# A change to a kernel

A Trainium2 kernel in raw Bass. Each change is traced through the code before it is run; then its result is given, and at the end why.

## The inputs

From the reference program:

~~~python
D_MODEL = 1024
BATCH = 1
SEQ = 256
DEPTH = 2
HEAD_DIM = 64
ROPE_DIM = HEAD_DIM // 4
ROPE_THETA = 500000.0
NORM_EPS = 1e-6
Q_BLOCK = 128
D_FF = 4 * D_MODEL
A_HEADS = 8
A_NOPE = HEAD_DIM - ROPE_DIM
A_KV_RANK = 256
IDX_HEADS = 8
IDX_DIM = 64
TOPK_MAX = 256
B_HEADS = 8
C_HEADS = 16
C_KV_GROUPS = 2
C_HPG = C_HEADS // C_KV_GROUPS
CMP_LEN = 32
CMP_STRIDE = 16
CMP_HIDDEN = 2 * HEAD_DIM
SEL_LEN = 64
SEL_N_MAX = 16
WINDOW = 512
N_BRANCH = 3
FORCE_SCORE = 1e4
AB_WIDTHS = (A_HEADS * HEAD_DIM, A_KV_RANK, ROPE_DIM, IDX_HEADS * IDX_DIM, IDX_DIM, IDX_HEADS,
             B_HEADS * HEAD_DIM, B_HEADS * HEAD_DIM, B_HEADS * HEAD_DIM, B_HEADS)
AB_IN = sum(AB_WIDTHS)
C_WIDTHS = (C_HEADS * HEAD_DIM,) + (C_KV_GROUPS * HEAD_DIM,) * 6 + (C_HEADS * N_BRANCH,)
C_IN = sum(C_WIDTHS)
MIX_WIDTH_AB = (A_HEADS + B_HEADS) * HEAD_DIM
MIX_WIDTH_C = C_HEADS * HEAD_DIM
N_EVEN = (DEPTH + 1) // 2
N_ODD = DEPTH // 2
DEPTH_2 = 1
N_MIXERS = 2
EXPAND = 2
EPS = 1e-6
def setup_inputs(seed=0):
    out = dict(first_inputs(seed))
    for name, value in second_inputs(seed + 1).items():
        if name != "x":
            out[name + "_2"] = value
    return out
def setup_inputs(seed=0):
    import zlib
    import numpy as np
    out = dict(_drawn_inputs(seed))
    spreads = {}
    factors = {'a_kv_norm': 8.0,
     'a_kidx_norm': 3.246,
     'c_b_gate': 4.165,
     'c_pe_k': 21.963,
     'c_pe_v': 8.0,
     'l0_norm_g_2': 3.899,
     'l0_q_norm_g_2': 8.0,
     'l0_k_norm_g_2': 8.0,
     'l0_lam_q1_2': 8.0,
     'l0_lam_k1_2': 8.0,
     'l0_lam_q2_2': 32.544,
     'l0_lam_k2_2': 26.04,
     'l0_head_norm_g_2': 23.799}
    for name, (base, spread) in spreads.items():
        noise = np.random.default_rng([zlib.crc32(name.encode()), seed]).standard_normal(out[name].shape)
        drawn = base * np.exp(spread * noise) if base else spread * noise
        out[name] = __import__('jax').numpy.asarray(drawn.astype(out[name].dtype))
    for name, factor in factors.items():
        out[name] = (out[name] * factor).astype(out[name].dtype)
    return out
~~~

## The kernel

This version passes the check below. Parts that the changes do not touch are left out, as marked.

~~~python
from contextlib import ExitStack
import numpy as np
import concourse.bass as bass
from concourse import mybir
F32 = mybir.dt.float32
F32R = mybir.dt.float32r
ALU = mybir.AluOpType
ACT = mybir.ActivationFunctionType
AX = mybir.AxisListType
P = 128
SEQ = 256
T = SEQ // P
# ... lines 13 to 43 left out
STEPS = 4
HPS = L_HEADS // STEPS
# ... lines 46 to 68 left out
UPS = 20
U_P = U_L + UPS - 4
UNITS = U_L + UPS * STEPS
TPP, PASSES = 10, 3
assert UPS % RAW == UPS % SPLIT == 0 and 2 * TPP == UPS and TPP * PASSES == FT - 2
# ... lines 74 to 77 left out
H_END = H_F + 4 * (STEPS - 1)
KEYS = P + SEQ
def l_unit(s):
    return U_L if s == 0 else U_P + UPS * (s - 1)
# ... lines 82 to 143 left out
    i, before = step
    return at(before * per + n, i, per)
def program(nc, x, stream, consts_d, cols_d, rows_d, sel_d, out):
    with ExitStack() as ctx:
# ... lines 148 to 234 left out
        l_squared, l_sums, l_rsqrt, l_normed = (sem(f"l_{n}") for n in ("squared", "sums", "rsqrt", "normed"))
# ... lines 236 to 333 left out
        def act_split(act, u, i=None):
            act.wait_ge(landed[u % RAW], at(16 * (u // RAW + 1), i, 16 * UPS // RAW))
            if u >= SPLIT:
                act.wait_ge(w_used, at(u - SPLIT + 1, i, UPS))
            nc.scalar.activation(wh[:, u % SPLIT, :], raw[:, u % RAW, :], ACT.Copy).then_inc(w_hi, 1)
        def dve_split(dve, u, i=None):
            dve.wait_ge(w_hi, at(u + 1, i, UPS))
# ... lines 341 to 380 left out
        def evac(eng, g, u_end, t, dst, scale, w, i=None, view=None):
            eng.wait_ge(w_used, at(u_end, i, UPS))
# ... lines 383 to 430 left out
        def z_out(z, n, dst, scale=None, bank=None):
            bank = pair[z % 2] if bank is None else bank
            d, s = dst.rearrange("p c s -> p (c s)"), bank[:, 0:n * SEQ]
            if z % 2 == 0:
                ins = nc.scalar.activation(d, s, ACT.Copy, scale=1.0 if scale is None else scale)
            elif scale is None:
                ins = nc.vector.tensor_copy(d, s)
            else:
                ins = nc.vector.tensor_scalar(d, s, scale, None, ALU.mult)
            ins.then_inc((z_act, z_dve)[z % 2], 1)
        def z_free(eng, z):
            if z >= 2:
                eng.wait_ge((z_act, z_dve)[z % 2], z // 2)
        fl = sml[:, 16:32].rearrange("p (t h) -> p t h", t=T)
        fe = sml[:, 32:48].rearrange("p (t h) -> p t h", t=T)
        lsg = sml[:, 48:64].rearrange("p (t h) -> p t h", t=T)
        wix = sml[:, 64:80].rearrange("p (t h) -> p t h", t=T)
        gate = sml[:, 96:192]
        gate_t = gate.rearrange("p (t b c) -> p t b c", t=T, b=3)
        vaf = va[:, :, :].rearrange("p t d -> p (t d)")
        xw = vaf[:, 0:2 * NJ * CG * N_CMP]
        xw_split = xhl[:, KD:KD + 4, :, :].rearrange("p c a s -> p (c a s)")
        xw_h = xw_split[:, 0:2 * NJ * CG * N_CMP]
        xw_l = xw_split[:, 2 * NJ * CG * N_CMP:4 * NJ * CG * N_CMP]
        pc = vaf[:, 0:T * C_HEADS * N_CMP]
        pct = vaf[0:HPG * N_CMP, 512:1024]
        vcb = ka[:, :, :, :].rearrange("p t h d -> p (t h d)")[0:HPG * N_CMP, 0:HPG * HD]
        kct = sml[:, 310:310 + CG * N_CMP]
        gx, gy = hr[0:CG * N_CMP, 0, :], hr[0:CG * N_CMP, 1, :]
        gk = sml[:, 450:480]
        gvr = hq[:, 0, 0:HPG * N_CMP]
        cmx = sml[:, 480:480 + T * C_HEADS]
        qss3, qrs3 = (sml[:, c:c + 32].rearrange("p (t h) -> p t h", t=T) for c in (208, 240))
        def spare(j):
            return (QK[:, 8 + 4 * j:12 + 4 * j, :].rearrange("p c s -> p (c s)")
                    .rearrange("p (t d) -> p t d", t=T))
        neg_lam, gain_col = sml[:, 303:304], col[:, G_HN:G_HN + 1]
        def o_ss(hd):
            return sml[:, 272 + 2 * hd:274 + 2 * hd]
        def o_eps(hd):
            return sml[:, 200 + 2 * hd:202 + 2 * hd]
        def o_rs(hd):
            return sml[:, 280 + 2 * hd:282 + 2 * hd]
        def tab(hd):
            return va[:, hd % 2, 0:KEYS]
        def prob(hd, a):
            return pr[:, a, :] if hd % 2 == 0 else o_tok[:, a, 512:512 + KEYS]
        def wt(hd):
# ... lines 479 to 494 stand in the diff
        STEPS_C = C_HEADS
        def c_keys(g):
            return QK[:, B_PAD + 2 * g:B_PAD + 2 * g + 2, :]
        FLOOR = -1e20
        def c_bank(st, t):
            return (pair, acc)[t][st % 2][:, 0:2 * (t + 1) * P]
        def c_pt(st, a):
            return (pt, pt2)[st % 2][:, a, :]
        def c_mix(st):
            return hr[:, st % 2, :].rearrange("p (a t d) -> p a t d", a=2, t=T)
        def c_stat(tile, st):
            return tile[:, 2 * st:2 * st + 2, :]
        WAKE = 12
        opening = (pair[0], pair[1], ptp, misc)
        @block.sync
        def _(sp):
            for t in range(T):
                nc.sync.dma_start(h[:, t, :], x[t]).then_inc(x_in, 16)
            def load(r, u):
                nc.sync.dma_start(raw[:, r, :], stream[u]).then_inc(landed[r], 16)
            for r in range(RAW):
                load(r, r)
            nc.sync.dma_start(cst[:, P:], consts_d[:, P:]).then_inc(c_in, 16)
            nc.sync.dma_start(sel_stage, sel_d).then_inc(sel_in, 16)
            nc.sync.dma_start(row[:, :], rows_d).then_inc(c_in, 16)
            with sp.Fori(0, UNITS // RAW - 1) as lap:
                for r in range(RAW):
                    sp.wait_ge(w_lo, lap * RAW + (r + 1))
                    load(r, lap * RAW + (r + RAW))
            for u in range(UNITS // RAW * RAW, UNITS):
                sp.wait_ge(w_lo, u - RAW + 1)
                load(u % RAW, u)
            for half in range(2):
                hs = slice(half * 512, (half + 1) * 512)
                for t in range(T):
                    sp.wait_ge(h_done, H_END - 3 + 2 * half + t)
                    nc.sync.dma_start(out[t][:, hs], h[:, t, hs]).then_inc(stored, 16)
            sp.wait_ge(stored, 2 * 16 * T)
        @block.tensor
        def _(pe):
            mm = nc.tensor.matmul
            def blocks(z0, blks, js, ready):
                for j in js:
                    ready(j)
                    z_free(pe, z0 + j)
                    pe_turn_z(pe, z0 + j, blks[2 * j:2 * j + 2])
            def keep_clock(bank, n):
                for _ in range(n):
# ... lines 543 to 553 left out
            def mlp(f0, u0, b, h0, next_b, next_h0):
                def up(f, u, i=None, blocks_k=range(KD)):
                    if blocks_k[0] == 0:
                        pe.wait_ge(w_lo, at(u + 1, i, UPS))
# ... lines 558 to 578 left out
                def down_ready(f, u, i=None):
                    pe.wait_ge(w_lo, at(u + 1, i, UPS))
# ... lines 581 to 919 left out
            mlp(FT, U_M1, 5, H_M0, 6, H_C)
            E0 = left(G_L)
            turns = {"weights": 0, "outputs": 0}
            def need(signal, n):
                if n > 0:
                    pe.wait_ge(signal, n)
            def ptp_free():
                need(l_w_out, turns["weights"])
                need(l_o_lo, turns["outputs"])
            def l_scores(s, hd):
                if hd == 0:
                    pe.wait_ge(z_act, z_count(s, 2))
                    pe.wait_ge(z_dve, z_count(s, 3))
                for a in range(2):
                    need(masked, 8 * s + 2 * hd + a - 1)
                    pe_scores(2 * hd + a, hd, 4 + hd, a)
            def l_turn_weights(s, hd):
                pe.wait_ge(l_weights, HPS * s + hd + 1)
                ptp_free()
                pe_turn_p(wt(hd)).then_inc(l_w_turned, 1)
                turns["weights"] += 1
            def l_mix(s, hd):
                pe.wait_ge(l_w_out, HPS * s + hd + 1)
                need(l_o_done, HPS * s + hd)
                if hd == 0:
                    pe.wait_ge(ev_act, E0 + 4 * s + 3)
                    pe.wait_ge(ev_dve, E0 + 4 * s + 3)
                v0 = 2 * GW + VDIM * hd
                pe_pv(misc, pt[:, hd % 2, :], lambda c: Y[:, c, v0:v0 + VDIM], VDIM).then_inc(l_pv_done, 1)
            def l_turn_output(s, hd):
                pe.wait_ge(l_o_done, HPS * s + hd + 1)
                if s < FAST:
                    ptp_free()
                elif hd > 0:
                    pe.wait_ge(masked, 8 * s + 8)
                    need(l_o_lo, HPS * s + (hd - 1 if hd == 3 else 0))
                for t in range(T):
                    last = nc.tensor.transpose(o_bank(s, hd)[:, t * P:(t + 1) * P],
                                               o_tok[:, t, hd * VDIM:(hd + 1) * VDIM], ident)
                last.then_inc(l_o_turned, 1)
                turns["outputs"] += s < FAST
            def l_turn_heads(s, j0):
                pe.wait_ge(l_normed, 2 * s + j0 // 2 + 1)
                if j0 == 0:
                    need(masked, 8 * s)
                else:
                    pe.wait_ge(z_act, z_count(s, 0))
                    pe.wait_ge(z_dve, z_count(s, 1))
# ... lines 968 to 982 stand in the diff
                    l_scores(FAST, (12, 14, 16, 17).index(u))
                if u == 14:
                    l_turn_weights(FAST, 0)
                if u == 15:
                    l_mix(FAST, 0)
                if u == 16:
                    l_turn_weights(FAST, 1)
                if u == 18:
                    l_mix(FAST, 1)
                    l_turn_output(FAST, 0)
                    l_turn_weights(FAST, 2)
            def behind(s, u):
# ... lines 995 to 1001 stand in the diff
                    attend_fast(u)
            def project(s):
                for j in range(4):
                    def free(j=j):
                        if j > 1:
                            pe.wait_ge(ev_act, E0 + 4 * s + j - 1)
                            pe.wait_ge(ev_dve, E0 + 4 * s + j - 1)
                        elif s == 1:
                            pe.wait_ge(ev_act, E0 + j + 3)
                            pe.wait_ge(ev_dve, E0 + j + 3)
                        elif s > 1:
                            pe.wait_ge(h_done, H_F + 4 * (s - 2) + 2 * j + 2)
                    pe_group(pe, j, l_unit(s) + 4 * j, 4, GW, free=free, block_b=6 if s == 0 and j == 0 else None,
                             after=lambda uu, j=j: behind(s, 4 * j + uu))
            def output(s):
                for half in range(2):
                    def free(half=half):
                        pe.wait_ge(ev_act, E0 + 4 * (s + 1) + half + 3)
                        pe.wait_ge(ev_dve, E0 + 4 * (s + 1) + half + 3)
                    pe_group(pe, half, l_unit(s + 1) + 16 + 2 * half, 2, GW, k0=o_block(s, 0), free=free,
                             ready=lambda uu: pe.wait_ge(l_o_lo, HPS * s + 2 * uu + 2), close=s + 1 < FAST,
                             after=lambda uu, half=half: behind(s + 1, 16 + 2 * half + uu))
            def last_output(hd, half):
                u = U_LAST + hd
                if half == 0:
                    pe.wait_ge(w_lo, u + 1)
                    pe.wait_ge(l_o_lo, HPS * FAST + hd + 1)
                k, ws = o_block(FAST, hd), slice(half * GW, (half + 1) * GW)
                for t in range(T):
                    ts = slice(t * P, (t + 1) * P)
                    last = mm3(acc[2 * half + t][:, :], xh[:, k, ts], xl[:, k, ts], wh[:, u % SPLIT, ws],
                               wl[:, u % SPLIT, ws], False, hd == HPS - 1)
                last.then_inc((l_half, w_used)[half], 1)
            project(0)
            for s in range(1, STEPS):
                project(s)
                output(s - 1)
            last_output(0, 0)
            l_mix(FAST, 2)
            l_turn_output(FAST, 1)
            last_output(0, 1)
            l_turn_weights(FAST, 3)
            last_output(1, 0)
            l_mix(FAST, 3)
            l_turn_output(FAST, 2)
            last_output(1, 1)
            last_output(2, 0)
            l_turn_output(FAST, 3)
# ... lines 1050 to 1053 left out
        def _(act):
# ... lines 1055 to 1090 left out
            def mlp(f0, u0, n, next_b, next_gain):
                def cross(f, u_end, i=None):
                    act.wait_ge(w_used, at(u_end, i, UPS))
# ... lines 1094 to 1097 left out
                def high(f, u_free, i=None):
                    act.wait_ge(sqr_done, at(f0 + f + 1, i, TPP))
                    act.wait_ge(w_used, at(u_free, i, UPS))
# ... lines 1101 to 1261 left out
                    evac(act, G_C + 3, U_CQ2 + 4, 0, Y[:, 0, CQ + GW:CQ + 2 * GW], rr(N_A1), GW)
                if it == 4:
                    act.wait_ge(z_turned, Z_C + 4)
                    z_out(Z_C + 3, 2, QK[:, 4:6, :], SCALE, acc[2])
                if it == 8:
                    act.wait_ge(dve_mid, 3)
                    s_.activation(pc[:, :], pc[:, :], ACT.Exp).then_inc(act_prep, 1)
                if it == 11:
                    for t in range(T):
                        act.wait_ge(pe_prep, 7 + t)
                        s_.activation(o_tok[:, t, 512:1024], acc[2 + t][:, :], ACT.Copy).then_inc(o_seeded, 1)
            output_and_turn(U_CO, 5, G_MLP1)
            mlp(FT, U_M1, N_M1, 6, G_L0)
            act.wait_ge(h_done, H_M1)
            act_sumsq(act, N_F, apart=True)
            for u in range(2):
                act_turn_block(act, 6, G_L0, (2 + u,))
                split(U_L + u + LEAD)
            for u in range(2, AHEAD):
                split(U_L + u + LEAD)
            E0 = left(G_L)
            def l_exponentials(s, hd):
                for a in range(2):
                    m = 2 * hd + a
                    act.wait_ge(negated, 8 * s + m + 1)
                    if HPS * s + hd >= 2:
                        act.wait_ge(l_weights, HPS * s + hd - 1)
                    for t, k0, nk in TK:
                        last = s_.activation(prob(hd, a)[:, k0:k0 + nk], sm[:, a, k0:k0 + nk], ACT.Exp,
                                             bias=nb[:, m, t:t + 1], scale=L_SCALE, accum_out=su[:, m, t:t + 1])
                    last.then_inc(exped, 1)
            def l_squares(s, hd):
                act.wait_ge(l_pv_done, HPS * s + hd + 1)
                for t in range(T):
                    o0 = t * VDIM
                    last = s_.activation(hr[:, hd % 2, o0:o0 + VDIM], misc[:, o0:o0 + VDIM], ACT.Square,
                                         accum_out=o_ss(hd)[:, t:t + 1])
                last.then_inc(l_o_squared, 1)
            def l_output_high(s, hd):
                act.wait_ge(l_o_turned, HPS * s + hd + 1)
                s_.activation(xh[:, o_block(s, hd), :], o_bank(s, hd), ACT.Copy, scale=gain_col).then_inc(l_o_hi, 1)
            def l_table_of(s, hd):
                if 2 * hd + 8 * s > 2:
                    act.wait_ge(masked, 8 * s + 2 * hd - 2)
                c = C_SLOPE + HPS * s + hd
                s_.activation(tab(hd), dist, ACT.Copy, scale=cst[:, c:c + 1]).then_inc(l_table, 1)
            def l_copy(s, hd):
                n = HPS * s + hd + 1
                act.wait_ge(l_w_turned, n)
# ... lines 1311 to 1328 stand in the diff
                if u == 16:
                    l_squares(FAST, 0)
                if u == 19:
                    l_output_high(FAST, 0)
                    l_squares(FAST, 1)
                if u in (9, 10, 14, 16):
                    l_table_of(FAST, (9, 10, 14, 16).index(u))
            def attend_fast_late(u):
                if u in (13, 15, 17, 18):
                    l_exponentials(FAST, (13, 15, 17, 18).index(u))
            def project(s, u):
                if u in (3, 7, 13, 15):
                    j = (3, 7, 13, 15).index(u)
                    if s > 0 and j == 2:
                        act.wait_ge(l_pv_done, HPS * s)
                    if s > 0 and j == 3:
                        act.wait_ge(l_o_done, HPS * s)
                    evac(act, j, l_unit(s) + 4 * j + 4, 0, Y[:, 0, j * GW:(j + 1) * GW], rr(N_L), GW)
                if u in (4, 8):
                    j = (4, 8).index(u)
# ... lines 1349 to 1356 stand in the diff
                    s_.activation(spare(2), Y[:, :, 3 * GW:4 * GW], ACT.Tanh, scale=0.5).then_inc(l_z_tanh, 1)
                for k, v in enumerate(z_turn_at(s)):
                    if u == v + 1:
                        j = 2 * k
# ... lines 1361 to 1366 stand in the diff
                    act.wait_ge(rstd_done, 6)
# ... lines 1368 to 1375 stand in the diff
                    if s == FAST:
                        attend_fast_late(u)
            split(UNITS - 1)
            l_copy(FAST, 3)
            l_squares(FAST, 2)
            l_output_high(FAST, 1)
            l_squares(FAST, 3)
            l_output_high(FAST, 2)
            l_output_high(FAST, 3)
        @block.gpsimd
        def _(pool):
            g = nc.gpsimd
            pc_ = Chain(pool, pool_c)
            g.memset(kid[:, :, :, :], 0.0)
            g.memset(decay[:].bitcast(F32), 0.0)
            g.memset(mhalf[:], -0.5)
            g.memset(mone[:], -1.0)
            g.memset(ones[:], 1.0)
            g.memset(eps[:, 0:1], EPS * HD)
            g.memset(eps[:, 1:2], EPS * VDIM)
            g.memset(zero[:].bitcast(F32), 0.0).then_inc(pool_const, 1)
            pool.wait_ge(pool_const, 1)
            def residual_rstd(n, count):
                pool.wait_ge(sq_done, count)
                pool_rsqrt(rr(n), ss(n), D, pc_.link).then_inc(rstd_done, 1)
            def mlp_rstd(n, count):
                pool.wait_ge(sq_done, count)
                pc_.link(pool_rsqrt(rr(n), ss(n), D, pc_.link))
                g.tensor_tensor(r2, rr(n), rr(n), ALU.mult).then_inc(rstd_done, 1)
            residual_rstd(N_A0, 1)
            pool.wait_ge(sel_in, 16)
            g.tensor_copy(selr[:, :, :].rearrange("p h q -> p (h q)"), sel_stage).then_inc(sel_set, 1)
            pool.wait_ge(c_in, 32)
            pool.wait_ge(ev_act, 1)
            pool.wait_ge(ev_dve, 1)
            tmp = hq[:, :, :].rearrange("p a s -> p (a s)")
            rope(g, pc_, Y[:, :, AKR:AKR + HD].unsqueeze(2), 1, tmp)
            for t in range(T):
                g.tensor_copy(ka[:, t, :, 0:ROPE], Y[:, t, AKR:AKR + ROPE].unsqueeze(1)
                              .broadcast_to([P, 8, ROPE])).then_inc(roped, 1)
            pool.wait_ge(a_stat, 1)
            pc_.link(pool_rsqrt(rr(S_CKV), ss(S_CKV), KV_RANK, pc_.link))
            pool_rsqrt(rr(S_KI), ss(S_KI), HD, pc_.link).then_inc(a_rstd, 1)
            pool.wait_ge(ev_act, left(G_QA))
            pool.wait_ge(ev_dve, left(G_QA))
            rope(g, pc_, heads_of(Y[:, :, AQI:AQI + 512], 8), 8, tmp, roped)
            pool.wait_ge(ev_act, left(G_KV))
            pool.wait_ge(ev_dve, left(G_KV))
# ... lines 1424 to 1445 left out
                                  v.unsqueeze(2).broadcast_to([P, CG, 2, HD])).then_inc(kv_doubled, 1)
            pool.wait_ge(dve_prep, 6)
            for it in range(STEPS_C + 3):
                if it == 1:
                    pool.wait_ge(ev_act, left(G_CO))
                    pool.wait_ge(ev_dve, left(G_CO))
                    rope(g, pc_, heads_of(Y[:, :, CQ + GW:CQ + 2 * GW], 8), 8, vaf[:, 512:1024], q_roped)
                if it < STEPS_C:
                    s_ = STEPS_AB + it
                    pc_.link(coefficients(s_))
                    g.tensor_tensor(c_stat(cf, s_), c_stat(rs, s_),
                                    gate_t[:, :, 1:3, it].rearrange("p t b -> p b t"), ALU.mult).then_inc(s_coef, 1)
                st = it - 3
                if st >= 0:
                    pool.wait_ge(s_scaled, STEPS_AB + st + 1)
                    if st == 8:
                        pool.wait_ge(o_seeded, 2)
                    tsum = hq[:, st % 2, 0:P].rearrange("p (t d) -> p t d", t=T)
                    pc_.link(g.tensor_tensor(tsum, c_mix(st)[:, 0], c_mix(st)[:, 1], ALU.add))
                    os = o_tok[:, :, st * HD:(st + 1) * HD]
                    g.tensor_tensor(os, os, tsum, ALU.add).then_inc(c_added, 1)
            mlp_rstd(N_M1, 4)
            pool.wait_ge(dve_prep, 14)
            g.tensor_tensor(fin2, row[:, R_FIN:R_FIN + D], row[:, R_FIN:R_FIN + D], ALU.mult).then_inc(fin_squared, 1)
            residual_rstd(N_F, 6)
            pc_.link(g.tensor_scalar(floor_l, ss(N_F), EPS / D, EPS * EPS, ALU.mult, ALU.add))
            pool.wait_ge(fin_summed, 2)
            pc_.link(g.tensor_scalar(rr(N_L), ss(N_L), 1.0 / D, 0.0, ALU.mult, ALU.add))
            pc_.link(g.tensor_tensor(rr(N_L), rr(N_L), floor_l, ALU.add))
            g.tensor_tensor(rr(N_L), rr(N_L), mhalf[:, 0:T], ALU.pow).then_inc(rstd_done, 1)
            pool.wait_ge(turned, 28)
            for t in range(T):
                g.tensor_tensor(h[:, t, :], h[:, t, :], row[:, R_FIN:R_FIN + D], ALU.mult).then_inc(h_done, 1)
            def norm(s, j):
                heads = slice(8 * j, 8 * j + 8)
                n = 4 * s + 2 * j
                pool.wait_ge(l_sums, 2 * s + j + 1)
                g.tensor_tensor(qrs3[:, :, heads], qss3[:, :, heads], eps[:, 0:1].unsqueeze(2).broadcast_to([P, T, 8]),
                                ALU.add).then_inc(l_rsqrt, 1)
                pool.wait_ge(l_rsqrt, n + 1)
                g.tensor_tensor(qrs3[:, :, heads], qrs3[:, :, heads], mhalf[:, 0:1].unsqueeze(2).broadcast_to([P, T, 8]),
                                ALU.pow).then_inc(l_rsqrt, 1)
            def rsqrt(s, hd):
                n = HPS * s + hd + 1
                pool.wait_ge(l_eps, n)
                pool.wait_ge(l_o_squared, n)
                g.tensor_tensor(o_rs(hd), o_ss(hd), o_eps(hd), ALU.add).then_inc(l_o_eps, 1)
                pool.wait_ge(l_o_eps, n)
                g.tensor_tensor(o_rs(hd), o_rs(hd), mhalf[:, 0:2], ALU.pow).then_inc(l_o_rsqrt, 1)
            norm(0, 0)
            norm(0, 1)
            for s in range(1, STEPS):
                p = s - 1
                norm(s, 0)
                rsqrt(p, 0)
                rsqrt(p, 1)
                norm(s, 1)
                rsqrt(p, 2)
                rsqrt(p, 3)
            for hd in range(HPS):
                rsqrt(FAST, hd)
        @block.vector
        def _(dve):
            v_ = nc.vector
            ch = Chain(dve, dve_c)
            def split(u, i=None):
                dve_split(dve, u, i)
            def group(g, u0, n, dst, scale, w, view=None, i=None):
                for uu in range(n):
                    split(u0 + uu + LEAD, i)
                evac(dve, g, u0 + n, 1, dst, scale, w, i, view)
            def residual_group(g, u0, n, half, i=None, ahead=True, scale=None):
                if ahead:
                    for uu in range(n):
                        split(u0 + uu + LEAD, i)
                dve.wait_ge(w_used, at(u0 + n, i, UPS))
                for t in range(T):
                    hs = h[:, t, half * 512:(half + 1) * 512]
                    if scale is None:
                        v_.tensor_tensor(hs, acc[2 * (g % 2) + t][:, :], hs, ALU.add).then_inc(h_done, 1)
                    else:
                        v_.scalar_tensor_tensor(out=hs, in0=hs, scalar=scale[:, t:t + 1], in1=acc[2 * (g % 2) + t][:, :],
                                                op0=ALU.mult, op1=ALU.add).then_inc(h_done, 1)
            def peaks(st):
                for t in range(T):
                    dve.wait_ge(s_scored, 2 * st + t + 1)
                    v_.tensor_reduce(c_stat(nb, st)[:, :, t], c_bank(st, t).rearrange("p (a k) -> p a k", a=2),
                                     AX.X, ALU.max, negate=True).then_inc(s_peaked, 1)
            def p_second(st):
                dve.wait_ge(s_turned, 2 * st + 2)
                if st >= 2:
                    dve.wait_ge(s_mixed, st - 1)
                v_.tensor_copy(c_pt(st, 1), ptp[:, 0:KEYS]).then_inc(s_copied, 1)
            def scaled(st, dst, coef):
                dve.wait_ge(s_mixed, st + 1)
                dve.wait_ge(s_coef, st + 1)
                v_.tensor_tensor(dst, misc[:, 0:2 * P].rearrange("p (a t d) -> p a t d", a=2, t=T),
                                 c_stat(coef, st).unsqueeze(3).broadcast_to([P, 2, T, HD]),
                                 ALU.mult).then_inc(s_scaled, 1)
            def output_and_turn(g, u0, b, gain, last_scaled):
                split(u0 + LEAD)
                last_scaled()
                for uu in (1, 2):
                    split(u0 + uu + LEAD)
                    dve_turn_block(dve, b - 1, ccs=(uu + 1,))
                split(u0 + 3 + LEAD)
                residual_group(g, u0, 4, 0, ahead=False)
                for uu in range(4, 8):
                    split(u0 + uu + LEAD)
                    if uu in (5, 6):
# ... lines 1556 to 1902 left out
                dve.wait_ge(l_table, HPS * s + hd + 1)
                bias = tab(hd)
                for a in range(2):
                    m = 2 * hd + a
                    n = 8 * s + m + 1
                    dve.wait_ge(scored, n)
                    if n > 2:
                        dve.wait_ge(exped, n - 2)
                    for t, k0, nk in TK:
                        last = v_.tensor_tensor_reduce(sm[:, a, k0:k0 + nk], pair[a][:, k0:k0 + nk],
                                                       bias[:, k0:k0 + nk], 1.0, -3.4e38, ALU.add, ALU.max,
                                                       mx[:, m, t:t + 1])
                    last.then_inc(masked, 1)
                    dve.wait_ge(masked, n)
                    v_.tensor_scalar(nb[:, m, :], mx[:, m, :], -L_SCALE, None, ALU.mult).then_inc(negated, 1)
            def l_combine(s, hd):
                n, m = HPS * s + hd + 1, 2 * hd
                dve.wait_ge(exped, 2 * n)
                v_.reciprocal(rs[:, m + 1, :], su[:, m + 1, :]).then_inc(l_recip, 1)
                v_.scalar_tensor_tensor(out=o_eps(hd), in0=su[:, m, :], scalar=EPS * VDIM, in1=su[:, m, :],
                                        op0=ALU.mult, op1=ALU.mult).then_inc(l_eps, 1)
                dve.wait_ge(l_recip, n)
                v_.scalar_tensor_tensor(out=cf[:, m, :], in0=rs[:, m + 1, :], scalar=neg_lam, in1=su[:, m, :],
                                        op0=ALU.mult, op1=ALU.mult).then_inc(l_coef, 1)
                dve.wait_ge(l_coef, n)
                for t, k0, nk in TK:
                    ks = slice(k0, k0 + nk)
                    last = v_.scalar_tensor_tensor(out=wt(hd)[:, ks], in0=prob(hd, 1)[:, ks],
                                                   scalar=cf[:, m, t:t + 1], in1=prob(hd, 0)[:, ks],
                                                   op0=ALU.mult, op1=ALU.add)
                last.then_inc(l_weights, 1)
            def l_gated(s, hd):
                dve.wait_ge(l_z_silu, s + 1)
                dve.wait_ge(l_o_rsqrt, HPS * s + hd + 1)
                for t in range(T):
                    o0 = t * VDIM
                    last = v_.scalar_tensor_tensor(
                        out=o_tok[:, t, hd * VDIM:(hd + 1) * VDIM], in0=misc[:, o0:o0 + VDIM],
                        scalar=o_rs(hd)[:, t:t + 1], in1=zs[:, t, hd * VDIM:(hd + 1) * VDIM],
                        op0=ALU.mult, op1=ALU.mult)
                last.then_inc(l_o_done, 1)
            def l_output_low(s, hd):
                dve.wait_ge(l_o_hi, HPS * s + hd + 1)
                k = o_block(s, hd)
                v_.scalar_tensor_tensor(out=xl[:, k, :], in0=o_bank(s, hd), scalar=gain_col,
                                        in1=xh[:, k, :].bitcast(F32), op0=ALU.mult, op1=ALU.subtract).then_inc(l_o_lo, 1)
            def l_normalise(s, j):
                dve.wait_ge(l_rsqrt, 4 * s + 2 * j + 2)
# ... lines 1951 to 1969 stand in the diff
                    l_peaks(FAST, (13, 15, 17, 18).index(u))
                if u == 18:
                    l_gated(FAST, 0)
                if u == 19:
                    dve.wait_ge(l_o_squared, HPS * FAST + 2)
                    l_output_low(FAST, 0)
            def attend_fast_late(u):
                if u in (14, 16, 18, 19):
                    l_combine(FAST, (14, 16, 18, 19).index(u))
            def project(s, u):
                if u in (3, 7, 13, 15):
                    j = (3, 7, 13, 15).index(u)
                    if s > 0 and j == 2:
                        dve.wait_ge(l_pv_done, HPS * s)
# ... lines 1984 to 1996 stand in the diff
                        dve.wait_ge(z_turned, Z_L + 4 * s + j + 1)
                        z_out(Z_L + 4 * s + j, 2, QK[:, 2 * j:2 * j + 2, :], col[:, (GQ, GK)[k]:(GQ, GK)[k] + 1])
                if u == (17 if s > 0 else 15):
                    dve.wait_ge(l_z_tanh, s + 1)
                    v_.scalar_tensor_tensor(out=zs, in0=spare(2), scalar=1.0, in1=zs, op0=ALU.add,
                                            op1=ALU.mult).then_inc(l_z_silu, 1)
                if 0 < s < FAST and u in (17, 19):
                    if s == 1:
                        dve.wait_ge(h_done, H_F)
# ... lines 2006 to 2011 stand in the diff
                    dve.wait_ge(rstd_done, 6)
# ... lines 2013 to 2023 stand in the diff
            l_gated(FAST, 1)
            split(UNITS - 1)
            l_output_low(FAST, 1)
            l_gated(FAST, 2)
            l_output_low(FAST, 2)
            l_gated(FAST, 3)
            l_output_low(FAST, 3)
            for half in range(2):
                if half == 0:
                    dve.wait_ge(l_half, HPS)
                else:
                    dve.wait_ge(w_used, UNITS)
                for t in range(T):
                    hs = h[:, t, half * 512:(half + 1) * 512]
                    v_.tensor_tensor(hs, acc[2 * half + t][:, :], hs, ALU.add).then_inc(h_done, 1)
def unit_stream(ab_w_in, a_w_uk, a_w_uv, ab_w_out, mlp_w1, mlp_w2, c_w_in, ck1, cv1, c_w_out, l_in, l_out):
    def columns(w, c0, c1):
        g = np.zeros((w.shape[0], GW), np.float32)
        g[:, :c1 - c0] = w[:, c0:c1]
        return g.reshape(-1, 2, P, GW).transpose(0, 2, 1, 3).reshape(-1, P, UW)
    def projection(w):
        n = w.shape[1]
        return [columns(w, c, min(c + GW, n)) for c in range(0, n, GW)]
    def by_pair(w):
        return w.reshape((CG, HPG) + w.shape[1:]).swapaxes(0, 1)
    def mlp(w1, w2):
        up = w1.reshape(KD, P, FT, P).transpose(2, 1, 0, 3).reshape(FT, 1, P, UW)
        down = w2.reshape(FT, 1, P, UW)
        out = [up[0], up[1]]
        for f in range(FT - 2):
            out += [up[f + 2], down[f]]
        return out + [down[FT - 2], down[FT - 1]]
    def compress(w):
        return [w.reshape(2, NJ // 2, P, P).transpose(0, 2, 1, 3).reshape(2, P, UW)]
    cut = np.split(ab_w_in, np.cumsum(AB_W)[:-1].tolist(), axis=1)
    parts = projection(np.concatenate([cut[k] for k in AB_ORDER[:5]], axis=1))
    parts += projection(cut[AB_ORDER[5]]) + projection(cut[AB_ORDER[6]]) + projection(a_w_uk) + projection(a_w_uv)
    parts += sum([projection(cut[k]) for k in AB_ORDER[7:]], []) + projection(np.roll(ab_w_out, B_HEADS * HD, axis=0))
    parts += mlp(mlp_w1[0], mlp_w2[0])
    q, kc, vc, ks, vs, kw, vw, gl = np.split(c_w_in, np.cumsum((1024, 128, 128, 128, 128, 128, 128)).tolist(), axis=1)
    q = by_pair(q.reshape(D, C_HEADS, HD).swapaxes(0, 1)).reshape(C_HEADS, D, HD).swapaxes(0, 1).reshape(D, -1)
    gl = by_pair(gl.reshape(D, C_HEADS, 3).swapaxes(0, 1)).reshape(C_HEADS, D, 3).transpose(1, 2, 0).reshape(D, -1)
    parts += projection(np.concatenate([kc, vc, gl], axis=1)) + projection(q[:, :GW])
    parts += compress(ck1) + compress(cv1) + projection(np.concatenate([ks, kw, vs, vw], axis=1)) + projection(q[:, GW:])
    parts += projection(by_pair(c_w_out.reshape(C_HEADS, HD, D)).reshape(-1, D))
    parts += mlp(mlp_w1[1], mlp_w2[1])
    for s in range(STEPS + 1):
        if s < STEPS:
            parts += [columns(l_in, j * BRANCH + s * GW, j * BRANCH + (s + 1) * GW) for j in range(4)]
        if 0 < s < STEPS:
            parts += projection(l_out[(s - 1) * GW:s * GW])
    parts += [l_out[(STEPS - 1) * GW:].reshape(HPS, P, UW)]
# ... lines 2076 to 2104 left out
~~~

## The check

Each version is built for the chip and then run in the instruction-level simulator with its race detector on. The run must end, and the outputs must be finite and agree with the reference within bounds. A version can fail by a data race, a semaphore race, a deadlock, NaN or inf, wrong values, a read of memory that it has not written, or a refusal by the build. The simulator fills memory that was never written with NaN and refuses most reads of bytes that still belong to an earlier tile.

## Change 1, to the kernel above

~~~diff
--- before.py
+++ after.py
@@ -479,16 +479,17 @@
             return (work, abias)[hd % 2]
         FAST = STEPS - 1
         AHEAD = 4
-        SCORE_AT, MIX_AT = (0, 2, 5, 7), (6, 8, 11, 13)
+        SCORE_AT, MIX_AT, O_TURN_AT = (12, 15, 18, 21), (18, 21, 24, 27), (21, 24, 27, 30)
+        def length(s):
+            return UPS - 4 if s == 0 else UPS
         def z_turn_at(s):
-            return (9, 11) if s == FAST else (10, 13)
+            return (9, 11)
         def z_count(s, j):
             return (Z_L + 4 * s + j) // 2 + 1
         def o_block(s, hd):
             return KD + 4 * (s % 2) + hd
         def o_bank(s, hd):
             return ptp[:, 0:SEQ] if s < FAST else (misc[:, SEQ:], pair[0][:, 0:SEQ], pair[1][:, 0:SEQ], pair[0][:, 0:SEQ])[hd]
-        O_TURN_AT = (9, 11, 13, 15)
         block = ctx.enter_context(nc.Block())
         STEPS_AB = A_HEADS // 2 + B_HEADS // 2
         FOX = B_HEADS // 2
@@ -968,15 +969,15 @@
                 for j in (j0, j0 + 1):
                     src = (j // 2) * GW + (j % 2) * 2 * P
                     pe_turn_z(pe, Z_L + 4 * s + j, [tiles_of(Y, src), tiles_of(Y, src + P)])
-            def attend(s, u):
+            def attend(s, p):
                 for hd in range(HPS):
-                    if u == SCORE_AT[hd]:
+                    if p == SCORE_AT[hd]:
                         l_scores(s, hd)
-                    if u == MIX_AT[hd] - 1:
+                    if p == MIX_AT[hd] - 1:
                         l_turn_weights(s, hd)
-                    if u == MIX_AT[hd]:
+                    if p == MIX_AT[hd]:
                         l_mix(s, hd)
-                    if u == O_TURN_AT[hd]:
+                    if p == O_TURN_AT[hd]:
                         l_turn_output(s, hd)
             def attend_fast(u):
                 if u in (12, 14, 16, 17):
@@ -995,7 +996,9 @@
                 if s == 0:
                     turn_rest(6, H_C, u)
                 if s > 0:
-                    attend(s - 1, u)
+                    attend(s - 1, u + length(s - 1))
+                if s < FAST:
+                    attend(s, u)
                 if u in z_turn_at(s):
                     l_turn_heads(s, 2 * z_turn_at(s).index(u))
                 if s == FAST:
@@ -1311,18 +1314,18 @@
                 if n > 2:
                     act.wait_ge(l_pv_done, n - 2)
                 s_.activation(pt[:, hd % 2, :], ptp[:, 0:KEYS], ACT.Copy).then_inc(l_w_out, 1)
-            def attend(s, u):
+            def attend(s, p):
                 for hd in range(HPS):
-                    if u == MIX_AT[hd]:
+                    if p == MIX_AT[hd]:
                         l_copy(s, hd)
-                    if u == SCORE_AT[hd] + 2:
+                    if p == SCORE_AT[hd] + 2:
                         l_exponentials(s, hd)
-                    if u == MIX_AT[hd] + 1:
+                    if p == MIX_AT[hd] + 1:
                         l_squares(s, hd)
-                    if u == O_TURN_AT[hd] + 1:
+                    if p == O_TURN_AT[hd] + 1:
                         l_output_high(s, hd)
-                if u in (3, 5):
-                    l_table_of(s, 2 + (u == 5))
+                if p in (8, 9, 15, 18):
+                    l_table_of(s, (8, 9, 15, 18).index(p))
             def attend_fast(u):
                 if u in (15, 17, 19):
                     l_copy(FAST, (15, 17, 19).index(u))
@@ -1349,8 +1352,6 @@
                     act.wait_ge(ev_act, E0 + 4 * s + j + 1)
                     act.wait_ge(ev_dve, E0 + 4 * s + j + 1)
                     s_.activation(spare(j), Y[:, :, j * GW:(j + 1) * GW], ACT.Square).then_inc(l_squared, 1)
-                if s < FAST and u in (12, 14):
-                    l_table_of(s, u // 2 - 6)
                 if u == (16 if s > 0 else 15):
                     act.wait_ge(ev_act, E0 + 4 * s + 4)
                     act.wait_ge(ev_dve, E0 + 4 * s + 4)
@@ -1361,6 +1362,7 @@
                         act.wait_ge(z_turned, Z_L + 4 * s + j + 1)
                         z_out(Z_L + 4 * s + j, 2, QK[:, 2 * j:2 * j + 2, :], col[:, (GQ, GK)[k]:(GQ, GK)[k] + 1])
             for u in range(16):
+                attend(0, u)
                 if u >= AHEAD:
                     split(U_L + u + LEAD)
                 if u == 3:
@@ -1368,8 +1370,10 @@
                 project(0, u)
             for s in range(1, STEPS):
                 for u in range(UPS):
-                    attend(s - 1, u)
-                    if s == FAST:
+                    attend(s - 1, u + length(s - 1))
+                    if s < FAST:
+                        attend(s, u)
+                    else:
                         attend_fast(u)
                     split(l_unit(s) + u + LEAD)
                     project(s, u)
@@ -1951,19 +1955,19 @@
                 v = heads_of(Y[:, :, j * GW:(j + 1) * GW], 8)
                 v_.tensor_tensor(v, v, qrs3[:, :, 8 * j:8 * j + 8].unsqueeze(3).broadcast_to([P, T, 8, HD]),
                                  ALU.mult).then_inc(l_normed, 1)
-            def attend(s, u):
+            def attend(s, p):
                 for hd in range(HPS):
-                    if u == O_TURN_AT[hd] + 1:
+                    if p == O_TURN_AT[hd] + 1:
                         l_output_low(s, hd)
                 for hd in range(HPS):
-                    if u == SCORE_AT[hd] + 1:
+                    if p == SCORE_AT[hd] + 1:
                         l_peaks(s, hd)
                 for hd in range(HPS):
-                    if u == SCORE_AT[hd] + 3:
+                    if p == SCORE_AT[hd] + 3:
                         l_combine(s, hd)
-            def attend_late(s, u):
+            def attend_late(s, p):
                 for hd in range(HPS):
-                    if u == MIX_AT[hd] + 1:
+                    if p == MIX_AT[hd] + 1:
                         l_gated(s, hd)
             def attend_fast(u):
                 if u in (13, 15, 17, 18):
@@ -1984,13 +1988,13 @@
                     if s > 0 and j == 3:
                         dve.wait_ge(l_o_done, HPS * s)
                     evac(dve, j, l_unit(s) + 4 * j + 4, 1, Y[:, 1, j * GW:(j + 1) * GW], rr(N_L), GW)
-                if u in (5, 9):
-                    j = (5, 9).index(u)
+                if u in (5, 8):
+                    j = (5, 8).index(u)
                     dve.wait_ge(l_squared, 2 * s + j + 1)
                     v_.tensor_reduce(qss3[:, :, 8 * j:8 * j + 8], spare(j).rearrange("p t (h d) -> p t h d", d=HD),
                                      AX.X, ALU.add).then_inc(l_sums, 1)
-                if u in (7, 11):
-                    l_normalise(s, u // 4 - 1)
+                if u in (7, 10):
+                    l_normalise(s, u // 3 - 2)
                 for k, v in enumerate(z_turn_at(s)):
                     if u == v + 1:
                         j = 2 * k + 1
@@ -2006,6 +2010,7 @@
                     residual_group((u - 17) // 2, l_unit(s) + u - 1, 2, (u - 17) // 2, ahead=False,
                                    scale=rr(N_F) if s == 1 else None)
             for u in range(16):
+                attend(0, u)
                 if u >= AHEAD:
                     split(U_L + u + LEAD)
                 if u == 3:
@@ -2013,11 +2018,15 @@
                 project(0, u)
             for s in range(1, STEPS):
                 for u in range(UPS):
-                    attend(s - 1, u)
-                    if s == FAST:
+                    attend(s - 1, u + length(s - 1))
+                    if s < FAST:
+                        attend(s, u)
+                    else:
                         attend_fast(u)
                     split(l_unit(s) + u + LEAD)
-                    attend_late(s - 1, u)
+                    attend_late(s - 1, u + length(s - 1))
+                    if s < FAST:
+                        attend_late(s, u)
                     project(s, u)
                     if s == FAST:
                         attend_fast_late(u)
~~~

### Trace

1. The hunks, in order.
- Tables: `SCORE_AT, MIX_AT, O_TURN_AT` become `(12, 15, 18, 21), (18, 21, 24, 27), (21, 24, 27, 30)`. `length(s)` is new, `z_turn_at` is always `(9, 11)`, and the old `O_TURN_AT` goes.
- PE `attend(s, p)`: the index is now a position p, which runs past the end of a step. It touches `pair`, `ptp`, `misc`, `pt`.
- PE `behind`: calls `attend(s - 1, u + length(s - 1))`, and also `attend(s, u)` for s < FAST.
- ACT `attend`: copies, exponentials, squares and output high move to p; all four tables are written at p = 8, 9, 15, 18 (`va`, `l_table`).
- ACT `project`: loses its own `l_table_of` call.
- ACT loops: call `attend` for both steps.
- DVE `attend` / `attend_late`: index p; `sm`, `mx`, `nb`, `o_tok`, `xl`.
- DVE `project`: sums at u = 5, 8; `l_normalise` at u = 7, 10.
- DVE loops: both steps, with `attend_late` for both.
- GpSimd: no hunk.

2. Tables by position. UPS = 20, so `length(0)` = 16 and `length(1)` = `length(2)` = 20. Step 0, head 0: scores at u = 12 of step 0, mix at p = 18, which is u = 2 of step 1, and output turn at p = 21, which is u = 5 of step 1. The last position is O_TURN_AT[3] + 1 = 31: u = 15 of step 1 for step 0, u = 11 of the next step for steps 1 and 2. Every position therefore falls inside the two loops; none is skipped.

3. PE scores against the query transposes. Do scores at u = 12 precede the operands? `l_turn_heads` runs at u = 9 and 11. `l_scores(s, 0)` waits `z_act` for `z_count(s, 2)` and `z_dve` for `z_count(s, 3)`, which the `z_out` calls at u = 10 and 12 meet. Does step s + 1 overwrite `pair` or `QK` too soon? Head 3 scores at p = 21, that is u = 5 of step 1 or u = 1 of later steps. The next `l_turn_heads(s + 1, 0)` waits `masked` >= 8 * (s + 1), so all eight score tiles have been consumed first. This closes.

4. ACT tables. For step 0, heads 0 and 1 are written at p = 8 and 9 without a wait, since `2 * hd + 8 * s > 2` is false. Head 2 at p = 15 waits `masked` >= 2, which `l_peaks(0, 0)` at p = 13 gives. Head 3 at p = 18 waits `masked` >= 4, from `l_peaks(0, 1)` at p = 16. For s = 1, head 0 at u = 8 waits `masked` >= 6 and head 1 waits 8; step 0's head 3 peaks are at p = 22, u = 6 of step 1. These close. Earlier users of `va` lie partly in left-out lines; the move from u = 12 to u = 8 is not judged there.

5. DVE sums and normalisation. Indices: `7 // 3 - 2` = 0 and `10 // 3 - 2` = 1, so the halves are right. The second reduction at u = 8 waits `l_squared` >= 2s + 2, from the ACT square at u = 8. The first `l_sums` increment of step s still comes at u = 5.

6. The per-head chain through GpSimd. DVE `l_gated(s, hd)` contains `dve.wait_ge(l_o_rsqrt, HPS * s + hd + 1)`. GpSimd supplies it in `rsqrt(s, hd)`. The GpSimd order, printed and unchanged, is:
`norm(0, 0)`, `norm(0, 1)`, then for s = 1: `norm(s, 0)`, `rsqrt(p, 0)`, `rsqrt(p, 1)`, `norm(s, 1)`, `rsqrt(p, 2)`, `rsqrt(p, 3)` with p = s - 1.
Does this order still match the order in which the DVE asks?
- `norm(1, 0)` begins with `pool.wait_ge(l_sums, 2 * s + j + 1)`, so `l_sums` >= 3.
- `l_sums` gets one increment per reduction: 1 and 2 in step 0, and the third in `project(1, 5)`, the call of `project` at u = 5 of step 1.
- DVE `l_gated(0, 0)` is called where p == MIX_AT[0] + 1 = 19. In step 1 the call is `attend_late(s - 1, u + length(s - 1))`, so u + 16 = 19 and u = 3.
- At u = 3 the DVE waits for `l_o_rsqrt` >= 1.

7. Who can give `l_o_rsqrt` = 1? Only `rsqrt(0, 0)`, which GpSimd issues after `norm(1, 0)`. `norm(1, 0)` stands at `l_sums` >= 3 with the value at 2. The third increment sits in the DVE stream at u = 5 of step 1, behind the DVE's own wait at u = 3. The Trainium skill's architecture overview gives each engine its own instruction stream, synchronised through semaphores, so a blocked wait holds everything behind it in that stream. The cycle is DVE u = 3 -> GpSimd `rsqrt(0, 0)` -> GpSimd `norm(1, 0)` -> DVE u = 5.

Could an increment from elsewhere break it? `l_sums` is a semaphore of this last layer, named with `l_squared` and `l_normed`; its only printed increment is the reduction, and the thresholds 2s + j + 1 match a count of exactly two per step. A surplus increment in left-out lines would make that wait meaningless in the passing kernel.

8. Why the passing order did not hang, as a check on the reading. There MIX_AT[0] = 6 put `l_gated(s - 1, 0)` at u = 7 of step s, after the sums at u = 5. Head 1 came at u = 9, beside the second sum: within u = 9 `attend_late` came before `project`, but GpSimd has `rsqrt(p, 1)` before `norm(s, 1)`. Head 2 came at u = 12, after the sum at u = 9. The fixed GpSimd order fits the old tables exactly.

9. The later steps. For s = 1, p = 19 is u = 19 of step 1 itself: `l_gated(1, 0)` waits `l_o_rsqrt` >= 5, behind `norm(2, 0)`, which needs `l_sums` >= 5 from u = 5 of step 2. The same cycle would recur, so it is not a one-off boundary case at step 0.

10. Remaining places. `l_o_done` feeds `l_mix(0, 1)` on PE at p = 21 through `need(l_o_done, 1)`, so PE stops at u = 5 of step 1, and the ACT squares of head 1 starve in turn. Could a race come before u = 3 of step 1? Up to there the scores, peaks, exponentials and combine of the first heads are chained by `scored`, `masked`, `negated`, `exped` and `l_weights`. `l_turn_weights(0, 0)` at p = 17 waits `l_weights`, and `l_mix` at p = 18 waits `l_w_out` and both evacuation counts. No unordered pair shows in the printed lines.

11. Weighing. The cycle of step 7 is made only of in-order waits, with no dependence on timing, so it is met on every schedule once the DVE reaches u = 3 of step 1. Nothing earlier in the printed lines fails. The forecast is a hang between the Vector and GpSimd streams, because the GpSimd order was not moved with the new positions.

Verdict before the run: it deadlocks (chance of passing: 3 in 100).

### Result

The version deadlocked.

~~~text
DeadlockException: Deadlock detected!
simulate(): machine quiescent with 21 timeline(s) still parked — deadlock:
  core 0 I-3225: parked on SemWait { wait: SyncWait { sync_type: semaphore, id: 202, ant_name: Some("l_o_done"), wait_mode: sem_ge_imm, wait_value: Some(1), wait_reg: None }, receive_overhead_ns: 12 }
  core 0 I-5607: parked on SemWait { wait: SyncWait { sync_type: semaphore, id: 120, ant_name: Some("ev_dve"), wait_mode: sem_ge_imm, wait_value: Some(17), wait_reg: None }, receive_overhead_ns: 8 }
  core 0 I-6353: parked on SemWait { wait: SyncWait { sync_type: semaphore, id: 182, ant_name: Some("l_sums"), wait_mode: sem_ge_imm, wait_value: Some(3), wait_reg: None }, receive_overhead_ns: 35 }
  core 0 I-7769: parked on SemWait { wait: SyncWait { sync_type: semaphore, id: 201, ant_name: Some("l_o_rsqrt"), wait_mode: sem_ge_imm, wait_value: Some(1), wait_reg: None }, receive_overhead_ns: 7 }
[cut]
~~~

## Trying a fix

Steps 6, 7 and 9 found this fault. The cut message shows `l_o_rsqrt` >= 1 and `l_sums` >= 3 both parked. GpSimd must issue `rsqrt(p, hd)` before any `norm` whose sums follow its `l_gated`: one head, then two, after step 0; three, then four, later.

~~~diff
--- before.py
+++ after.py
@@ -1501,10 +1501,13 @@
             for s in range(1, STEPS):
                 p = s - 1
+                first, second = (sum(m + 1 - length(p) <= u for m in MIX_AT) for u in (5, 8))
+                for hd in range(first):
+                    rsqrt(p, hd)
                 norm(s, 0)
-                rsqrt(p, 0)
-                rsqrt(p, 1)
+                for hd in range(first, second):
+                    rsqrt(p, hd)
                 norm(s, 1)
-                rsqrt(p, 2)
-                rsqrt(p, 3)
+                for hd in range(second, HPS):
+                    rsqrt(p, hd)
             for hd in range(HPS):
                 rsqrt(FAST, hd)
~~~

`l_gated` falls at u = 3, 6, 9, 12 after step 0 and at u = -1, 2, 5, 8 after later steps, before the sums of u = 5 and 8 when they coincide. The new GpSimd order follows that, and every count still rises by head and step. The printed waits then close through u = 19. The remaining risk is a race that the hang hid, above all over scratch or banks used in left-out lines. A pass is likely. Chance of passing: 80 in 100.

The patched version passed the check.

The pass confirms that the reordered GpSimd stream serves every `l_gated` and `l_normalise` wait; the patched version was not run on a chip. It cures the fault, adds no wait and keeps all of change 1. The feared race did not show. The pair `(5, 8)` in the patch copies the positions of the sums in the Vector `project` by hand, so moving those again would need this line changed too.

## Why change 1 failed

The rule is that a blocked wait holds everything behind it in its stream, while other engines help only through semaphores. It comes from the code's semaphore counts and the Trainium skill's architecture overview.

Before the change, `l_gated(s - 1, 0)` came at u = 7 of step s, after the sum at u = 5, so `norm(s, 0)` had its sums before the Vector engine waited for `rsqrt(s - 1, 0)`; step 8 gives heads 1 and 2.

A chip would hang too (not run).

The trace in hindsight. The forecast was right, and steps 6 and 7 decided it.

Step 10 is false in "`l_mix(0, 1)` on PE at p = 21 through `need(l_o_done, 1)`, so PE stops": at p = 21 head 0 is handled first, and `l_turn_output(0, 0)` already waits for `l_o_done` >= 1. Its ACT remark is not what stops ACT: head 1's squares come at u = 6, while at u = 4 ACT waits for `ev_dve` >= E0 + 5, an evacuation behind the Vector wait at u = 3. I-5607 is likely that wait; E0 is not printed.

Step 4 left earlier users of `va` open in left-out lines; the patched version passes with the same table positions.

To carry over. When work on one engine is moved to earlier or later loop positions, compare its new order of waits and increments with the fixed order of every engine that serves it, here the `norm` and `rsqrt` calls on GpSimd, even where the diff has no hunk there.
